# A change to a kernel

A Trainium2 kernel in Tile. Each change is traced through the code before it is run; then its result is given, and at the end why.

## The inputs

From the reference program:

~~~python
D_MODEL = 1024
BATCH = 1
SEQ = 1024
DEPTH = 1
EPS = 1e-6
POOL_WINDOWS = (2, 4, 8, 16)
N_POOL_GROUPS = len(POOL_WINDOWS)
POOL_WIDTH = D_MODEL // 2
POOL_GC = POOL_WIDTH // N_POOL_GROUPS
HEAD_DIM = 64
N_Q_HEADS = (D_MODEL // 2) // HEAD_DIM
N_KV_HEADS = 2
GROUP = N_Q_HEADS // N_KV_HEADS
ATTN_WIDTH = N_Q_HEADS * HEAD_DIM
KV_WIDTH = N_KV_HEADS * HEAD_DIM
WINDOW = 128
BLOCK = 128
NEG_INF = -1e30
ROPE_THETA = 500000.0
ROT_DIM = HEAD_DIM // 4
N_BRANCHES = 2
GATE_WIDTH = N_BRANCHES * D_MODEL
IN_SPLITS = (POOL_WIDTH, POOL_WIDTH + ATTN_WIDTH, POOL_WIDTH + ATTN_WIDTH + KV_WIDTH,
             POOL_WIDTH + ATTN_WIDTH + 2 * KV_WIDTH)
IN_WIDTH = POOL_WIDTH + ATTN_WIDTH + 2 * KV_WIDTH + GATE_WIDTH
D_FF = 4 * D_MODEL
kernel_name = "hybrid_pool_swa_sink_gated_block"
_drawn_inputs = setup_inputs
def setup_inputs(seed: int = 0) -> dict:
    key = jax.random.key(seed)
    ks = jax.random.split(key, 16)
    nrm = jax.random.normal
    f32 = jnp.float32
    def gain(k):
        return 1.0 + 0.1 * nrm(k, (DEPTH, D_MODEL), f32)
    return {
        "x": nrm(ks[0], (BATCH, SEQ, D_MODEL), f32),
        "g_mix_pre": gain(ks[1]),
        "w_in": nrm(ks[2], (DEPTH, D_MODEL, IN_WIDTH), f32) * D_MODEL ** -0.5,
        "b_in": 0.02 * nrm(ks[3], (DEPTH, IN_WIDTH), f32),
        "w_pool": nrm(ks[4], (DEPTH, N_POOL_GROUPS, POOL_GC, POOL_GC), f32) * POOL_GC ** -0.5,
        "pool_scale": 1.0 + 0.1 * nrm(ks[5], (DEPTH, POOL_WIDTH), f32),
        "attn_sinks": 0.5 * nrm(ks[6], (DEPTH, N_Q_HEADS), f32),
        "w_branch_pool": nrm(ks[7], (DEPTH, POOL_WIDTH, D_MODEL), f32) * POOL_WIDTH ** -0.5,
        "w_branch_attn": nrm(ks[8], (DEPTH, ATTN_WIDTH, D_MODEL), f32) * ATTN_WIDTH ** -0.5,
        "w_out": nrm(ks[9], (DEPTH, D_MODEL, D_MODEL), f32) * D_MODEL ** -0.5,
        "g_mix_post": gain(ks[10]),
        "g_mlp_pre": gain(ks[11]),
        "w_up": nrm(ks[12], (DEPTH, D_MODEL, D_FF), f32) * D_MODEL ** -0.5,
        "w_down": nrm(ks[13], (DEPTH, D_FF, D_MODEL), f32) * D_FF ** -0.5,
        "g_mlp_post": gain(ks[14]),
    }
def setup_inputs(seed=0):
    import zlib
    import numpy as np
    out = dict(_drawn_inputs(seed))
    spreads = {}
    factors = {'b_in': 3.3, 'attn_sinks': 8.0}
    for name, (base, spread) in spreads.items():
        noise = np.random.default_rng([zlib.crc32(name.encode()), seed]).standard_normal(out[name].shape)
        drawn = base * np.exp(spread * noise) if base else spread * noise
        out[name] = __import__('jax').numpy.asarray(drawn.astype(out[name].dtype))
    for name, factor in factors.items():
        out[name] = (out[name] * factor).astype(out[name].dtype)
    return out
~~~

## The kernel

This version passes the check below. Parts that the changes do not touch are left out, as marked.

~~~python
import numpy as np
from contextlib import ExitStack, nullcontext
import concourse.bass as bass
import concourse.tile as tile
from concourse import mybir
from concourse._compat import with_exitstack
F32 = mybir.dt.float32
F32R = mybir.dt.float32r
AF = mybir.ActivationFunctionType
ALU = mybir.AluOpType
AX = mybir.AxisListType
P = 128
S = 1024
D = 1024
NT = S // P
NK = D // P
# ... lines 17 to 19 left out
NH = 8
HD = 64
ROT = 16
THETA = 500000.0
F = 4096
NF = F // P
HEAD_ORDER = (0, 4, 1, 5, 2, 6, 3, 7)
# ... lines 27 to 44 stand in the diff
    cp = ctx.enter_context(tc.tile_pool(name="cp", bufs=1))
    bcp = ctx.enter_context(tc.tile_pool(name="bcp", bufs=2))
    st = ctx.enter_context(tc.tile_pool(name="st", bufs=3))
    wp = ctx.enter_context(tc.tile_pool(name="wp", bufs=6))
    sp = ctx.enter_context(tc.tile_pool(name="sp", bufs=3))
    psa_pool = tc.tile_pool(name="psa", bufs=1, space=bass.MemoryType.PSUM)
    psum = {"pool": psa_pool.__enter__(), "bufs": {"sc": 2, "mm": 4}}
    z_dram, y_dram, u_dram, s_dram = (spill[i:j] for i, j in ((0, 16), (16, 20), (20, 24), (24, 28)))
    cnt = [0]
    def nm(s):
        cnt[0] += 1
        return f"{s}_{cnt[0]}"
    def stage(shape):
        return st.tile([P] + shape, F32, tag="st", name=nm("st"))
    def wslot(shape):
        return wp.tile([P] + shape, F32R, tag="wh", name=nm("wh"))
    yp_pool = tc.tile_pool(name="yy", bufs=4, side="right")
    yy = yp_pool.__enter__()
    ga_ = ctx.enter_context(tc.tile_pool(name="ga", bufs=6))
    ap_pool = tc.tile_pool(name="ap", bufs=1)
    ap_ = ap_pool.__enter__()
    def at(tag, bufs, shape, dt=F32):
        return ap_.tile([P] + shape, dt, tag=tag, name=nm(tag), bufs=bufs)
    def bank(tag, shape=None):
        return psum["pool"].tile([P] + (shape or [512]), F32, tag=tag, name=nm(tag), bufs=psum["bufs"][tag])
    def small(n=8, tag="sm"):
        return sp.tile([P, n], F32, tag=tag, name=nm(tag))
    def flat(t):
        return t.rearrange("p a b -> p (a b)")
    def f32(ap):
        return ap.bitcast(F32)
    def split(hi, lo, src, eng=dve, first=None):
        if first is None:
            act.copy(hi, src)
        else:
            first.tensor_copy(hi, src)
        return eng.tensor_tensor(lo, src, f32(hi), ALU.subtract)
    def rsqrt(out_r, sums, n):
        s = small()
        act.activation(s[:, :n], sums, AF.Sqrt, scale=1.0 / D, bias=eps)
        ms = small()
        dve.tensor_scalar(ms[:, :n], sums, 1.0 / D, EPS, ALU.mult, ALU.add)
        r = small()
        dve.reciprocal(r[:, :n], s[:, :n])
        t = small()
        if n == 1:
            dve.scalar_tensor_tensor(t[:, :1], r[:, :1], r[:, :1], ms[:, :1], ALU.mult, ALU.mult)
        else:
            dve.tensor_tensor(t[:, :n], r[:, :n], r[:, :n], ALU.mult)
            dve.tensor_tensor(t[:, :n], t[:, :n], ms[:, :n], ALU.mult)
        dve.tensor_scalar(t[:, :n], t[:, :n], -0.5, 1.5, ALU.mult, ALU.add)
        dve.tensor_tensor(out_r, r[:, :n], t[:, :n], ALU.mult)
# ... lines 97 to 116 left out
    cst = cp.tile([P, C_N], F32, name="cst")
    vec = cp.tile([P, V_N], F32, name="vec")
    snk = cp.tile([P, NH], F32, name="snk")
    nsnk = cp.tile([P, NH], F32, name="nsnk")
    r1 = cp.tile([P, NT], F32, name="r1")
    eps = cp.tile([P, 1], F32, name="eps")
    zeros = nc.const_aps.tensor(0.0, [P, 512], F32).bitcast(F32R)
    ws_first = stage([768])
    nc.scalar.dma_start(ws_first[:, :512], w_qkv[0][:, :512])
    dve.memset(eps, EPS)
    pad = sp.tile([P, 32], F32, name="pad", bufs=1)
    dve.memset(pad, NEG)
    warm = small(1, "warm")
    act.activation(warm, eps, AF.Identity)
    ident = cst[:, C_ID:C_ID + P]
    from_prev = cst[:, C_MASK:C_MASK + P].bitcast(mybir.dt.uint32)
    own_t = cst[:, C_MASK + P:C_MASK + 2 * P]
    neg = pad[:, :1]
    def bcast(src, n):
        t = bcp.tile([P, 1024], F32, tag="bc", name=nm("bc"))
        nc.sync.dma_start(t[:, :n], src.unsqueeze(0).broadcast_to([P, n]))
        return t
    xpool = tc.tile_pool(name="xp", bufs=16, side="right", reuse_waits="tile")
# ... lines 140 to 223 stand in the diff
        a, b = pre[h] = stage([2, 2, 256]), stage([2, 2, 256])
        for t, c in ((a, 0), (b, 2)):
            for i in range(2):
                nc.sync.dma_start(t[:, i].rearrange("p m (k n) -> p m k n", n=P),
                                  w_ba[4 * h + i:4 * h + i + 3:2, :, c:c + 2, :].rearrange("m p k n -> p m k n"))
    def presum(h):
        (a11, a21), (a12, a22) = ([flat(t[:, i]) for i in range(2)] for t in pre[h])
# ... lines 231 to 239 left out
    def presum_store(h):
        a, b = pre.pop(h)
        for j, t in enumerate((b[:, 1], a[:, 0], b[:, 0], a[:, 1])):
            nc.sync.dma_start(s_dram[2 * h:2 * h + 2, :, 256 * j:256 * j + 256].rearrange("m p c -> p m c"), t)
    presum_load(0)
    khi = at("khi", 1, [S], F32R)
# ... lines 246 to 298 stand in the diff
    def wide(ap):
        return ap.unsqueeze(1).unsqueeze(1).broadcast_to([P, 2, 2, P])
    def score_all(n):
        for g in range(2):
            score(n, g)
    def score(n, g):
        qt = qts[n]
        k0 = max(n - 1, 0) * P
        nk = 2 * P if n else P
        if g == 0:
            scores[n] = at("s8", 3, [2, 4, P])
        s4 = scores[n][:, :, 2 * g:2 * g + 2, :]
        sb = bank("sc", [2, 2, 256])
        for i in range(2):
            m = 2 * g + i
            for j, (qx, kx) in enumerate(((0, klo), (1, khi), (0, khi))):
                for kv in range(2):
                    r = slice(kv * HD, (kv + 1) * HD)
                    pe.matmul(sb[:, kv, i, :nk], qt[r, qx, m * P:(m + 1) * P], kx[r, k0:k0 + nk],
                              start=j == 0, stop=j == 2)
        act.copy(s4, sb[:, :, :, nk - P:nk])
        prev[n, g] = s4, sb[:, :, :, :P] if n else wide(neg)
    prev, soft = {}, {}
    def score_prev(n, g):
        s4, other = prev.pop((n, g))
        dve.copy_predicated(s4, wide(from_prev), other)
    def softmax_max(n):
        s8 = scores[n].rearrange("p a b k -> p (a b) k")
        nmx, es, den = (sp.tile([P, NH], F32, tag=t, name=nm(t)) for t in ("nmx", "es", "den"))
        dve.tensor_reduce(nmx, s8, AX.X, ALU.max)
# ... lines 329 to 331 left out
    def softmax_exp(n, heads):
        s8, nmx, es, den = soft[n]
# ... lines 334 to 337 left out
    def softmax_scale(n):
        s8, nmx, es, den = soft.pop(n)
# ... lines 340 to 343 left out
    def attend_t(n):
        s8 = scores.pop(n)
        pt = [at("s4", 4, [NH, P], F32R) for _ in range(2)]
        bs = bank("sc", [2, 4, P])
        for kv in range(2):
            for m in range(4):
                pe.transpose(bs[:, kv, m], s8[:, kv, m], ident)
        split(*(flat(t) for t in pt), bs.rearrange("p a b k -> p (a b k)"))
        probs[n] = pt, None
    def attend_own(n):
        if n:
            pt = probs[n][0]
            pc = [at("s4", 4, [NH, P], F32R) for _ in range(2)]
            for t, s in zip(pc, pt):
                dve.tensor_tensor(t, f32(s), own_t.unsqueeze(1).broadcast_to([P, NH, P]), ALU.mult)
            probs[n] = pt, pc
    WINDOW = ((HD, 0), (3 * HD, 4 * HD))
    def attend_v(n):
        pt, pc = probs.pop(n)
        yt = yy.tile([P, 2, 512], F32, tag="y", name=nm("yt"))
        vp = ((vs[n - 1], pt), (dvs[n], pc)) if n else ((vs[0], pt),)
        yb = bank("sc", [2, 512])
        mms = [(kv, v, p, ph) for v, p in vp for ph in range(2) for kv in range(2)]
        for j, (kv, v, p, ph) in enumerate(mms):
            c = WINDOW[kv][ph]
            pe.matmul(yb[:, kv], v[:, c:c + P], p[ph][:, 4 * kv:4 * kv + 4].rearrange("p i q -> p (i q)"),
                      start=j < 2, stop=j >= len(mms) - 2)
        act.copy(flat(yt), flat(yb))
        for kv in range(2):
            attend_store(nc.sync, n, yt, kv, kv)
        halves[n] = yt
    halves = {}
    def attend_store(q, n, yt, kv, h, **how):
        q.dma_start(y_dram[:, kv * HD:(kv + 1) * HD, n * P:(n + 1) * P].rearrange("m p q -> p m q"),
                    yt[h * HD:(h + 1) * HD, kv, :].rearrange("p (m q) -> p m q", q=P), **how)
    def attend_sum(n):
# ... lines 380 to 390 stand in the diff
        hi, lo = wslot(shape), wslot(shape)
        split(hi, lo, ws)
        return hi, lo
    def mm_fm(bs, whi, wlo, rhs, nk):
        for k in range(nk):
            for th in range(2):
                for hl in range(2):
                    pe.matmul(bs[th], whi[:, k, :], rhs(k, hl, th), start=k == 0 and hl == 0, stop=False)
            for th in range(2):
                pe.matmul(bs[th], wlo[:, k, :], rhs(k, 0, th), start=False, stop=k == nk - 1)
    def xr(k, hl, th):
        return xs_[k][th][:, hl, :]
    OPERAND = {1: "B11", 2: "B21", 3: "B22", 4: "T4", 5: "T1", 6: "T2", 7: "T3"}
    class Pairs:
        def __init__(self, src, big, result, close_first, close0, close1, close_third):
            self.src, self.big, self.result = src, big, result
# ... lines 407 to 411 left out
        def load(self, f, t=None):
            t = stage([NK, P]) if t is None else t
            nc.sync.dma_start(t, self.src[f])
            self.raw[f] = t
        def operand(self, p, i):
            r0, r1_ = self.raw[2 * p], self.raw.get(2 * p + 1)
            if i in (5, 6, 3):
                if p not in self.sums:
                    self.sums[p] = ga_.tile([P, 2, 4, P], F32, tag="ga", name=nm("ws"))
                    dve.tensor_tensor(self.sums[p][:, 0], r1_[:, :4], r1_[:, 4:], ALU.add)
                src, s2 = self.sums[p][:, 0], self.sums[p][:, 1]
                if i == 6:
                    dve.tensor_tensor(s2, src, r0[:, :4], ALU.subtract)
                    src = s2
                elif i == 3:
                    src = r0[:, 4:]
                    dve.tensor_tensor(src, src, s2, ALU.subtract)
            elif i == 7:
                src = r0[:, :4]
                dve.tensor_tensor(src, r0[:, :4], r1_[:, :4], ALU.subtract)
            else:
                src = r0[:, :4] if i == 1 else r0[:, 4:] if i == 2 else r1_[:, 4:]
# ... lines 434 to 436 left out
        def both(self, p, i, j, src, tile_):
            hi, lo = tile_([2, 4, P]), tile_([2, 4, P])
# ... lines 439 to 442 left out
            t = self.sums[p] = ga_.tile([P, 2, 4, P], F32, tag="ga", name=nm("ws"))
# ... lines 444 to 457 left out
        def mm(self, b, p, i, kts=range(4), after=False):
# ... lines 459 to 472 left out
        def start(self, p, b, src=None):
# ... lines 474 to 534 left out
    def ar(shape):
        return ga_.tile([P] + shape, F32R, tag="ga", name=nm("ar"))
    def half(p, i):
        if i == 1:
            gt.f0[p] = ga_.tile([P, S], F32, tag="ga", name=nm("f0"))
        f, b = gt.f0[p], bank("mm")
        for kt in range(4):
# ... lines 542 to 548 left out
            yield 3 * 0.227
        act.copy(f[:, 512:] if i == 1 else f[:, :512], b)
        if i == 2:
            nc.sync.dma_start(f_spill(p), gt.f0.pop(p))
    def load_wb(gi):
        ws = stage([D])
        nc.sync.dma_start(ws, w_bp[gi])
        sc = vec[:, V_PS + gi:V_PS + gi + 1]
        def high():
            wb[gi] = wslot([D]), wslot([D])
            act.activation(wb[gi][0], ws, AF.Identity, scale=sc)
        def low():
            dve.scalar_tensor_tensor(wb[gi][1], ws, sc, f32(wb[gi][0]), ALU.mult, ALU.subtract)
        (lazy if gi > 1 else between[0]).extend((high, low))
    def wb_mm(gi):
        whi, wlo = wb[gi]
        t = ga_.tile([P, D], F32, tag="ga", name=nm("wt"))
        bs = [bank("mm") for _ in range(2)]
        for dj, b in enumerate(bs):
            if dj:
                yield 3 * 0.227
            for j, (ph, w) in enumerate(((0, whi), (1, whi), (0, wlo))):
                pe.matmul(b, wpts[0][:, ph, gi, :], w[:, dj * 512:(dj + 1) * 512], start=j == 0, stop=j == 2)
        for dj, b in enumerate(bs):
            act.copy(t[:, dj * 512:(dj + 1) * 512], b)
        nc.sync.dma_start(wbp_dram[:, :, gi, :].rearrange("m c n -> c m n"), t.rearrange("c (m n) -> c m n", n=P))
        yield 3 * 0.227
    wpts = []
    spilled = (8, 9, 0, 1, 2, 3, 4, 5)
# ... lines 578 to 603 stand in the diff
            if j == 0:
                between[0].append(lambda: gt.operand(*steps[1]))
                between[0].append(lambda: gt.operand(*steps[2]))
            between[0].append(lambda j=j: gt.operand(*steps[j + 3]))
            if i == 1:
                gt.load(2 * steps[j + 4][0])
# ... lines 610 to 612 left out
            yield from half(p, i)
            if j % 4 == 3:
                flush(lazy)
                yield from wb_mm(gi)
    stream = others()
    owed = [0.0]
    def fill(t):
        owed[0] += t
        while owed[0] > 0:
            c = next(stream, None)
            if c is None:
                owed[0] = 0.0
                return
            owed[0] -= c
    chains = {}
    def chain_start(gi):
        f = chains[gi][0]
        act.activation(f, f, AF.Identity, bias=vec[:, V_BU + gi:V_BU + gi + 1])
        chains[gi] = f, 1
    def chain_steps(gis):
        for gi in gis:
            f, step = chains[gi]
            w = WINDOWS[gi]
            if gi % 2 == 0:
                t = g32([S])
# ... lines 638 to 644 stand in the diff
            dve.tensor_copy(t[:, :step], f[:, :step])
            if step == 1:
                chain_u.append((gi, f))
            chains[gi] = t, 2 * step
    chain_u = []
    def chain_neg():
        if chain_u:
            gi, f = chain_u.pop(0)
            act.activation(f, f, AF.Identity, scale=-1.0 * WINDOWS[gi])
            nc.scalar.dma_start(u_dram[gi], f)
    pool_raw = {}
    def pool_diff(gi):
        w, (t, step) = WINDOWS[gi], chains.pop(gi)
        dve.scalar_tensor_tensor(t[:, :w - 1], t[:, :w - 1], 1.0 * w, cst[:, C_CNT:C_CNT + w - 1], ALU.mult, ALU.mult)
        nc.gpsimd.dma_start(t, u_dram[gi], accum_op=ALU.add)
        pool_raw[gi] = t
    def pool_split(gi, tile_):
        hi, lo = ysp[gi] = [flat(tile_([2, 512])) for _ in range(2)]
        t, r = pool_raw.pop(gi), 1.0 / WINDOWS[gi]
        act.activation(hi, t, AF.Identity, scale=r)
        dve.scalar_tensor_tensor(lo, t, r, f32(hi), ALU.mult, ALU.subtract)
    def gate_first(f, b):
        act.copy(f, b)
    def gate_close(m, f):
        gate_finish(m, f)
    def gate_finish(m, f):
        dve.tensor_tensor(f, f, rb, ALU.mult)
# ... lines 672 to 676 left out
        act.activation(f, f, AF.Sigmoid, bias=vec[:, V_BG + m:V_BG + m + 1])
# ... lines 678 to 682 left out
    def gate_result():
        return flat(yy.tile([P, 2, 512], F32, tag="y", name=nm("z")))
# ... lines 685 to 687 left out
    def load_x(kt, place):
        for k in (kt, 4 + kt):
            t = place()
            nc.sync.dma_start(t, xt[k])
            raw_x.setdefault(kt, []).append(t)
    def scale_gate(kt):
        a = raw_x[kt][0]
        act.activation(a, a, AF.Identity, scale=vec[:, V_G + kt:V_G + kt + 1])
    def sum_gate(kt):
        gb = vec[:, V_G + 4 + kt:V_G + 5 + kt]
        a0, a1, b0, b1 = (t[:, th * 512:(th + 1) * 512] for t in raw_x[kt] for th in range(2))
# ... lines 699 to 702 left out
    def split_gate(kt, place):
        for names, src in zip((("T1", "T3"), ("T4", "T2")), raw_x.pop(kt)):
            hi, lo = place(), place()
            split(flat(hi), flat(lo), src)
            for i, n in enumerate(names):
                gt.X[n][kt] = hi[:, i, :], lo[:, i, :]
    for kt in range(4):
        for n, (k, th) in (("B11", (kt, 0)), ("B21", (4 + kt, 0)), ("B22", (4 + kt, 1))):
# ... lines 711 to 744 stand in the diff
        softmax_exp(0, range(3, 8))
        score_prev(1, 0)
# ... lines 747 to 753 stand in the diff
        wpts.append(wpt)
        fill(3.7)
        for n in range(NT):
            attend_t(n)
            attend_own(n)
            if n == 0:
                presum(1)
            flush(due[0])
            if n + 1 < NT:
                early = 1.0 if n > 2 else 0.0
                softmax_exp(n + 1, range(4))
                fill(early)
                softmax_exp(n + 1, range(4, 8))
# ... lines 767 to 772 stand in the diff
                hurry[0] = False
            else:
                fill(4.0)
                split_gate(0, lambda: xp.tile([P, 2, 512], F32R, tag="x", name=nm("T")))
            if n == 6:
                scale_gate(0)
# ... lines 779 to 784 left out
            hurry[0] = n < NT - 3
            fill(1.2 if n < NT - 1 else 0.0)
            hurry[0] = False
            if n + 2 < NT:
                score_all(n + 2)
                if n == 0:
                    presum(1)
                score_prev(n + 2, 0)
                score_prev(n + 2, 1)
            if n == 2:
# ... lines 795 to 804 stand in the diff
            if n + 2 < NT:
                softmax_max(n + 2)
            if n:
                attend_sum(n - 1)
        gt.sums56(8)
        gt.sums37(8)
        fill(1e3)
# ... lines 812 to 816 left out
        attend_sum(NT - 1)
    ap_pool.__exit__(None, None, None)
    psa_pool.__exit__(None, None, None)
    psum["pool"] = ctx.enter_context(tc.tile_pool(name="ps", bufs=4, space=bass.MemoryType.PSUM,
                                                reuse_waits="tile"))
    psum["bufs"] = {"at": 4, "mm": 4}
    gp_pool = tc.tile_pool(name="gp", bufs=17, reuse_waits="tile")
# ... lines 824 to 828 left out
    def g_place():
        return g32([S])
    def load_f0(p):
        f = gt.f0[p] = ga_.tile([P, S], F32, tag="ga", name=nm("f0")) if 1 <= p <= 7 else g32([S])
# ... lines 833 to 835 left out
    def xp_tile(shape):
        return xp.tile([P] + shape, F32R, tag="x", name=nm("wx"))
# ... lines 838 to 840 left out
    with tc.manual_schedule(engines={mybir.EngineType.PE, mybir.EngineType.DVE, mybir.EngineType.Activation,
                                     mybir.EngineType.SP}):
        load_x(1, g_place)
        load_x(2, g_place)
        gt.m1(6, bank("mm"), ga_.tile([P, S], F32, tag="ga", name=nm("f0")))
        gt.split37(8, wslot)
        gt.split56(8, wslot)
        gt.m1(7, bank("mm"), ga_.tile([P, S], F32, tag="ga", name=nm("f0")))
# ... lines 849 to 912 left out
    def attn_lo(name, o):
        hi, lo = attn[name]
# ... lines 915 to 922 left out
        act.activation(flat(t), flat(t), AF.Identity, scale=-1.0)
# ... lines 924 to 928 left out
    def yp_tile(shape):
        return xp.tile([P] + shape, F32R, tag="x", name=nm("yp"))
# ... lines 931 to 936 left out
    with tc.manual_schedule(engines=MANUAL):
# ... lines 938 to 942 left out
        gt.mm(gt.chain[0], 0, 6, after=True)
# ... lines 944 to 949 left out
        gt.mm(gt.chain[0], 0, 7, after=True)
# ... lines 951 to 1024 left out
        hi = wslot([NK, P])
        act.copy(flat(hi), flat(ba_sums[p]))
        ba_sums[p] = ba_sums[p], hi
    def ba_sums_lo(p):
        q, hi = ba_sums.pop(p)
        lo = wslot([NK, P])
        dve.tensor_tensor(flat(lo), flat(q), flat(f32(hi)), ALU.subtract)
        ba_put(p, (5, 6, 3, 7), hi, lo)
    def ba_mm(b, p, i, after=False):
# ... lines 1034 to 1044 left out
        ba_mm(b, p, 2, after=True)
        dve.tensor_tensor(z[:, U], z[:, U], b, ALU.mult)
    def ba_m6(p):
        ba_f[p] = ga_.tile([P, S], F32, tag="ga", name=nm("fv"))
# ... lines 1049 to 1061 left out
        ba_mm(b, p, 4, after=True)
# ... lines 1063 to 1065 left out
        ba_mm(b, p, 3, after=True)
        dve.tensor_tensor(f, f, b, ALU.add)
        dve.tensor_tensor(z[:, V], z[:, V], f, ALU.mult)
    with tc.manual_schedule(engines=MANUAL):
# ... lines 1070 to 1080 left out
        gt.mm(c, 6, 4, after=True)
# ... lines 1082 to 1084 left out
        gt.mm(e, 6, 3, after=True)
# ... lines 1086 to 1100 left out
        gt.mm(b7, 7, 4, after=True)
# ... lines 1102 to 1108 left out
        gt.mm(b5, 7, 3, after=True)
# ... lines 1110 to 1161 left out
        act.activation(dst, src, AF.Identity, scale=-1.0)
# ... lines 1163 to 1166 left out
    def merged(m):
        zp = zm[m]
        first, second = zp[:, :512], zp[:, 512:]
        if m < 4:
            if m % 2 == 0:
                s3raw.append(ga_.tile([P, 2, 512], F32, tag="ga", name=nm("s3")))
# ... lines 1173 to 1180 left out
    def sum4(k):
        first = zm[4 + k][:, :512]
# ... lines 1183 to 1185 left out
    def wo_split(name, c, src, tile_):
        hi, lo = tile_(name + "h"), tile_(name + "l")
# ... lines 1188 to 1199 left out
    def wo_early(name):
        return yy.tile([P, D], F32R, tag="y", name=nm(name))
    def wraw(shape):
        return wp.tile([P] + shape, F32, tag="wh", name=nm("qr"))
# ... lines 1204 to 1214 left out
        for th in range(2):
# ... lines 1216 to 1220 left out
    with tc.manual_schedule(engines=MANUAL):
# ... lines 1222 to 1251 left out
    xqpool = tc.tile_pool(name="xq", bufs=4, side="right", reuse_waits="tile")
    xq = xqpool.__enter__()
    opool = tc.tile_pool(name="wo", bufs=12, side="right", reuse_waits="tile")
# ... lines 1255 to 1258 left out
    junk_b = bcp.tile([P, D], F32, tag="bc", name="junk_b")
# ... lines 1260 to 1273 left out
    def wo_mm(bs, a, w, after=False):
# ... lines 1275 to 1330 left out
        tmp = ga_.tile([P, 2, 512], F32, tag="ga", name=nm("tt"))
# ... lines 1332 to 1334 left out
        act.activation(t3, b12, AF.Identity, scale=g1)
# ... lines 1336 to 1344 left out
    def both_splits(n1, n2, kt, src):
        hi, lo = (yy.tile([P, 2, 512], F32R, tag="y", name=nm(n1)) if kt == 0 else
                  fp.tile([P, 2, 512], F32R, tag="T", name=nm(n1)) for _ in range(2))
# ... lines 1348 to 1355 left out
    def up_close0(m, f):
        act.activation(f[:, 512:], f[:, 512:], AF.Relu)
        act.activation(f, f, AF.Square)
        def store():
# ... lines 1360 to 1363 left out
            s4 = (g32([S]) if m < 2 * NF0 else bcp.tile([P, S], F32, tag="bc", name=nm("s4")))
# ... lines 1365 to 1388 left out
            else:
                q.dma_start(fd[:, 0, :], f[:, :512])
                hi, lo = g[:, :512], f[:, 512:]
# ... lines 1392 to 1394 left out
            def last_part():
                hi, lo = s4[:, :512], s4[:, 512:]
# ... lines 1397 to 1425 left out
    with tc.manual_schedule(engines=MANUAL):
# ... lines 1427 to 1443 left out
        def s12(k):
            hi, lo = gr([D]), gr([D])
# ... lines 1446 to 1482 left out
    with tc.manual_schedule(engines={mybir.EngineType.PE}):
# ... lines 1484 to 1536 left out
    fpool = tc.tile_pool(name="fp", bufs=12, side="right", reuse_waits="tile")
# ... lines 1538 to 1552 left out
        up.m1(p, bank("mm"), bcp.tile([P, S], F32, tag="bc", name=nm("f0")) if p < 6 else None)
# ... lines 1554 to 1556 left out
    with tc.manual_schedule(engines={mybir.EngineType.PE}):
# ... lines 1558 to 1616 left out
    up.rest(0, ga_.tile([P, S], F32, tag="ga", name="f1_first"), b6, b7, bank("at"), done=(6, 7),
            b4=bank("mm"))
    for p in range(1, NP):
        first = p < NF0
# ... lines 1621 to 1670 left out
    rpool = tc.tile_pool(name="rp", bufs=16, side="right", reuse_waits="tile")
    rp = rpool.__enter__()
    dl = ctx.enter_context(tc.tile_pool(name="dl", bufs=16, reuse_waits="tile"))
# ... lines 1674 to 1690 left out
    def later(name, s_):
# ... lines 1692 to 1742 left out
        tt = res["T", s_] = (bcp.tile([P, 4, 256], F32, tag="bc", name=nm("T")) if s_ == NS - 1 else
                             dl.tile([P, 4, 256], F32, tag="x", name=nm("T"), bufs=9))
# ... lines 1745 to 1761 left out
    PARTS = {1: (0, 0, 2, 0), 2: (0, 2, 2, 2), 3: (1, 2, 2, 3), 4: (0, 3, 3, 3), 5: (1, 0, 3, 0), 6: (1, 1, 3, 2),
# ... lines 1763 to 1767 left out
    def quarters_mm(i, s_):
# ... lines 1769 to 1778 left out
        for q in order:
            fs, fk, ws, wk = PARTS[q]
# ... lines 1781 to 1802 left out
    def down_mm(i, s_, bs, after, order, last=(NS - 1, 1)):
# ... lines 1804 to 1810 left out
        squared.append(act.activation(junk, v, AF.Square, scale=ROOT_D, accum_out=sq[:, dj, n:n + 1]))
# ... lines 1812 to 1901 left out
        for name, first, n in LOADS:
# ... lines 1903 to 1938 left out
    def down_step(j, i, s_):
# ... lines 1940 to 1975 left out
        for t in range(4):
            if i == 1:
                act.copy(u[t], bs[t])
            elif i == 2:
                act.copy(c11[t], bs[t])
            elif i == 4:
                n = 4 + t
                late = [(s2, k2, t2) for s2, t2 in LATE_ORDER[t] for k2 in range(2)]
                if t == 3:
                    down_mm(i, s_, bs, False, late[:-2], late[-3])
                    with tc.manual_schedule(engines=CORE):
# ... lines 1987 to 1994 left out
    with tc.manual_schedule(engines={mybir.EngineType.DVE}):
        for j in range(1, AHEAD):
            operands(*steps[j])
        for j, step in enumerate(steps[:-1]):
            down_step(j, *step)
    down_step(len(steps) - 1, *steps[-1])
    rpool.__exit__(None, None, None)
def _layout(inputs):
    a = {k: np.asarray(v) for k, v in inputs.items()}
# ... lines 2004 to 2011 stand in the diff
    x = a["x"][0]
    consts = np.zeros((P, C_N), f)
    consts[:, C_ID:C_ID + P] = np.eye(P, dtype=f)
    consts[:, C_MASK:C_MASK + P] = np.triu(np.ones((P, P), f), 1)
# ... lines 2016 to 2023 stand in the diff
        b_in[:512].reshape(4, P).T,
# ... lines 2025 to 2030 stand in the diff
        ("x", x.reshape(NT, P, D)),
# ... lines 2032 to 2042 stand in the diff
        ("w_bp", a["w_branch_pool"][0].reshape(4, P, D)),
        ("w_ba", fm(a["w_branch_attn"][0].reshape(NH, HD, D)[list(HEAD_ORDER)].reshape(512, D), 8)),
        ("w_o", a["w_out"][0].reshape(NK, P, D)),
        ("w_up", fm(a["w_up"][0], NF)),
        ("w_dn", a["w_down"][0].reshape(NF, P, D)),
    ]
def kernel(**inputs):
# ... lines 2050 to 2053 left out
    for name, arr in _layout(inputs):
        arrays[f"in_{name}_dram"] = np.ascontiguousarray(arr)
        args.append(nc.dram_tensor(f"in_{name}_dram", arr.shape, F32, kind="ExternalInput").ap())
    x1 = nc.dram_tensor("x1_dram", (NT, P, D), F32, kind="Internal").ap()
    spill = nc.dram_tensor("spill_dram", (28, P, S), F32, kind="Internal").ap()
    wbp = nc.dram_tensor("wbp_dram", (8, P, 4, P), F32, kind="Internal").ap()
    fd = nc.dram_tensor("f_dram", (NF // 2, P, 9, 512), F32, kind="Internal").ap()
    out = nc.dram_tensor("out_0_dram", (NT, P, D), F32, kind="ExternalOutput").ap()
    with tile.TileContext(nc) as tc:
        block_kernel(tc, *args, x1, spill, wbp, fd, out)
    r = run_bass_kernel_spmd(nc, [arrays], core_ids=[0])
    return r.results[0]["out_0_dram"].reshape(1, S, D)
~~~

## The check

Each version is built for the chip and then run in the instruction-level simulator with its race detector on. The run must end, and the outputs must be finite and agree with the reference within bounds. A version can fail by a data race, a semaphore race, a deadlock, NaN or inf, wrong values, a read of memory that it has not written, or a refusal by the build. The simulator fills memory that was never written with NaN and refuses most reads of bytes that still belong to an earlier tile. Tile gives a tile its slot at its first write; tiles of one tag take their slots in the order in which the code first writes them, while other ready work may be reordered; a deadlock over slots is found when the kernel is built.

## Change 1, to the kernel above

~~~diff
--- before.py
+++ after.py
@@ -27,18 +27,17 @@
 PASSES = ((0, 0), (0, 1), (1, 0))
 C_ID = 0
 C_MASK = C_ID + P
-C_COS = C_MASK + 2 * P
-C_SIN = C_COS + NT * 8
-C_CNT = C_SIN + NT * 8
+C_CNT = C_MASK + 2 * P
 C_N = C_CNT + 16
 V_G = 0
 V_BU = V_G + 8
 V_BG = V_BU + 4
 V_PS = V_BG + 16
 V_ONE = V_PS + 4
-V_N = V_ONE + 1
+V_BQ = V_ONE + 1
+V_N = V_BQ + 6
 @with_exitstack
-def block_kernel(ctx: ExitStack, tc, xt, x, consts, vecs, sinks, b_qkv, g_post, g_mlp, g_mlp_post,
+def block_kernel(ctx: ExitStack, tc, xt, x, consts, vecs, sinks, rot, g_post, g_mlp, g_mlp_post,
                  w_qkv, w_u, w_g, w_pool, w_bp, w_ba, w_o, w_up, w_dn, x1_dram, spill, wbp_dram, f_dram, out):
     nc = tc.nc
     act, dve, pool, pe = nc.scalar, nc.vector, nc.gpsimd, nc.tensor
@@ -140,84 +139,90 @@
     xp = xpool.__enter__()
     xs_ = []
     wq, wkv = [], []
-    def mm_q(n, k, bq):
-        for j, (xh, h) in enumerate(PASSES):
-            pe.matmul(bq, xs_[k][n // 4][:, xh, n % 4 * P:(n % 4 + 1) * P], wq[k][:, h, :],
-                      start=k == 0 and j == 0, stop=k == NK - 1 and j == 2)
-    def bkv_of(n):
-        return bkv[n // 2 * 2][:, n % 2, :] if n < 4 else bkv[n][:, 0, :]
-    def mm_kv(n, k, joint=False):
-        for j, (xh, h) in enumerate(PASSES):
-            pe.matmul(bkv_of(n), xs_[k][n // 4][:, xh, n % 4 * P:(n % 4 + 1) * P],
-                      wkv[k // 2][:, h, k % 2, :], start=k == 0 and j == 0 and not (joint and n % 2),
-                      stop=k == NK - 1 and j == 2 and not (joint and n % 2 == 0))
-    bq01, bq23 = bank("sc", [2, 512]), bank("sc", [2, 512])
-    bq = {0: bq01[:, 0, :], 1: bq01[:, 1, :], 2: bq23[:, 0, :], 3: bq23[:, 1, :]}
+    def w_in_of(f, k, h):
+        return wq[k][:, h, f * P:(f + 1) * P] if f < 4 else wkv[k // 2][:, h, k % 2, (f - 4) * P:(f - 3) * P]
+    def mm_in(f, th, k, a=0, b=512):
+        for j, (wh, xh) in enumerate(PASSES):
+            pe.matmul(b_in[f, th][:, a:b], w_in_of(f, k, wh), xs_[k][th][:, xh, a:b],
+                      start=k == 0 and j == 0 and a == 0, stop=k == NK - 1 and j == 2)
+    b_in = {}
+    for f in (0, 2):
+        t = bank("sc", [2, 512])
+        b_in[f, 0], b_in[f + 1, 0] = t[:, 0, :], t[:, 1, :]
     bz = bank("mm")
-    bkv = {0: bank("mm", [2, 256]), 2: bank("mm", [2, 256])}
+    for f in (4, 5):
+        b_in[f, 0] = bank("mm")
     for j in range(9):
         pe.matmul(bz, zeros[:, :P], zeros, start=j == 0, stop=j == 8)
-    def scaled(t, xs, gk, th, a, b):
-        src = xs[:, th * 512 + a:th * 512 + b]
-        act.activation(t[:, 0, a:b], src, AF.Identity, scale=gk)
-        dve.scalar_tensor_tensor(t[:, 1, a:b], src, gk, f32(t[:, 0, a:b]), ALU.mult, ALU.subtract)
-    later = []
-    ssq = small()
-    def square_row(n):
-        t = at(*(("qkv", 3) if n % 2 == 0 else ("s4", 4)), [S])
+    def scaled(k, th, xs, a=0, b=512):
+        t, gk = xs_[k][th], vec[:, V_G + k:V_G + k + 1]
+        act.activation(t[:, 0, a:b], xs[:, a:b], AF.Identity, scale=gk)
+        dve.scalar_tensor_tensor(t[:, 1, a:b], xs[:, a:b], gk, f32(t[:, 0, a:b]), ALU.mult, ALU.subtract)
+    ssq = sp.tile([P, NT], F32, name="ssq", bufs=1)
+    def square_row(n, t):
         nc.sync.dma_start(t, x[n])
         act.activation(t, t, AF.Square, accum_out=ssq[:, n:n + 1])
-    for k in range(NK):
-        xs = at("s4", 4, [S])
-        ws = stage([768]) if k else ws_first
-        if k < 2:
+    rb = bcp.tile([P, 1024], F32, tag="bc", name="rb_all")
+    tv = bcp.tile([P, 1024], F32, tag="bc", name="tv")
+    def make_rb(th):
+        c, n = slice(th * 512, (th + 1) * 512), slice(4 * th, 4 * th + 4)
+        rsqrt(r1[:, n], ssq[:, n], 4)
+        row = z_dram[0][0][c]
+        nc.gpsimd.dma_start(row.rearrange("(n p) -> p n", p=P), r1[:, n])
+        nc.gpsimd.dma_start(rb[:, c], row.unsqueeze(0).broadcast_to([P, 512]))
+    with tc.manual_schedule(engines={mybir.EngineType.PE}):
+        for k in range(NK):
+            if k % 2 == 0:
+                xs = at("s4", 4, [S])
+                wkv.append(ga_.tile([P, 2, 2, 256], F32R, tag="ga", name=nm("wkv")))
+            xk = xs[:, k % 2 * 512:(k % 2 + 1) * 512]
+            ws = stage([768]) if k else ws_first
             if k == 0:
                 nc.sync.dma_start(vec, vecs)
-            for a, b in ((0, 256), (256, 512)) if k == 0 else ((0, 512),):
-                nc.sync.dma_start(xs[:, a:b], xt[k][:, a:b])
-            if k:
+                for a, b in ((0, 256), (256, 512)):
+                    nc.sync.dma_start(xk[:, a:b], xt[k][:, a:b])
+                nc.sync.dma_start(ws[:, 512:], w_qkv[k][:, 512:])
+            else:
+                nc.sync.dma_start(xk, xt[k][:, :512])
                 nc.sync.dma_start(ws, w_qkv[k])
+            xs_.append([xp.tile([P, 2, 512], F32R, tag="x", name=nm("x")) for _ in range(2)])
+            q = wslot([2, 512]) if k < 6 else ga_.tile([P, 2, 512], F32R, tag="ga", name=nm("wq"))
+            kv = wkv[-1]
+            wq.append(q)
+            if k == 0:
+                split(q[:, 0, :], q[:, 1, :], ws[:, :512], first=dve)
+                scaled(k, 0, xk, 0, 256)
+                scaled(k, 0, xk, 256, 512)
             else:
-                nc.sync.dma_start(ws[:, 512:], w_qkv[k][:, 512:])
-            later.append((k, xs))
-        else:
-            nc.sync.dma_start(xs, xt[k])
-            nc.sync.dma_start(ws, w_qkv[k])
-            if k == 2:
-                for i, t in later:
-                    nc.sync.dma_start(t[:, 512:], xt[i][:, 512:])
-        halves_ = [xp.tile([P, 2, 512], F32R, tag="x", name=nm("x")) for _ in range(2)]
-        gk = vec[:, V_G + k:V_G + k + 1]
-        q = wslot([2, 512]) if k < 6 else ga_.tile([P, 2, 512], F32R, tag="ga", name=nm("wq"))
-        if k % 2 == 0:
-            wkv.append(ga_.tile([P, 2, 2, 256], F32R, tag="ga", name=nm("wkv")))
-        kv = wkv[-1]
-        first = k == 0
-        if first:
-            split(q[:, 0, :], q[:, 1, :], ws[:, :512], first=dve)
-        for a, b in ((0, 256), (256, 512)) if first else ((0, 512),):
-            scaled(halves_[0], xs, gk, 0, a, b)
-        if not first:
-            split(q[:, 0, :], q[:, 1, :], ws[:, :512])
-        split(kv[:, 0, k % 2, :], kv[:, 1, k % 2, :], ws[:, 512:])
-        if k >= 2:
-            scaled(halves_[1], xs, gk, 1, 0, 512)
-        xs_.append(halves_)
-        wq.append(q)
+                scaled(k, 0, xk)
+                split(q[:, 0, :], q[:, 1, :], ws[:, :512])
+            split(kv[:, 0, k % 2, :], kv[:, 1, k % 2, :], ws[:, 512:])
+            if k == 0:
+                for a in (0, 256):
+                    for f in range(4):
+                        mm_in(f, 0, k, a, a + 256)
+            elif k < 6:
+                for f in range(4):
+                    mm_in(f, 0, k)
+            if k < 6:
+                for f in (4, 5):
+                    mm_in(f, 0, k)
+        for f in (4, 5, 0, 1, 2, 3):
+            for k in (6, 7):
+                mm_in(f, 0, k)
         for n in range(4):
-            mm_q(n, k, bq[n])
-        for n in range(4):
-            mm_kv(n, k, joint=True)
-        if k == 2:
-            for i, t in later:
-                scaled(xs_[i][1], t, vec[:, V_G + i:V_G + i + 1], 1, 0, 512)
-        if k >= 5:
-            square_row(k - 5)
-    for n in range(3, NT):
-        square_row(n)
+            square_row(n, at("qkv", 3, [S]) if n < 3 else at("s4", 4, [S]))
+        make_rb(0)
+        for k in range(NK):
+            if k % 2 == 0:
+                xs = flat(yy.tile([P, 2, 512], F32, tag="y", name=nm("xs")))
+            nc.sync.dma_start(xs[:, k % 2 * 512:(k % 2 + 1) * 512], xt[k][:, 512:])
+            scaled(k, 1, xs[:, k % 2 * 512:(k % 2 + 1) * 512])
+        for n in range(4, NT):
+            square_row(n, at("s8", 3, [2, 4, P]).rearrange("p a b k -> p (a b k)") if n < 7 else at("s4", 4, [S]))
+        make_rb(1)
     nc.sync.dma_start(cst, consts)
     nc.sync.dma_start(snk, sinks.unsqueeze(0).broadcast_to([P, NH]))
-    bq_b = bcast(b_qkv, 768)
     dve.tensor_scalar(nsnk, snk, -1.0, None, ALU.mult)
     pre = {}
     def presum_load(h):
@@ -246,53 +251,68 @@
     klo = at("klo", 1, [S], F32R)
     vs, dvs = {}, {}
     qts = {}
-    tfs = {}
-    def tf_of(n):
-        if n not in tfs:
-            tfs[n] = flat(yy.tile([P, 2, 512], F32, tag="y", name=nm("tf"))) if n in (2, 3, 7) else at("qkv", 3, [1024])
-        return tfs[n]
-    def pre_q(n):
-        dve.scalar_tensor_tensor(tf_of(n)[:, :512], bq[n], r1[:, n:n + 1], bq_b[:, :512], ALU.mult, ALU.add)
-    def pre_kv(n):
-        dve.scalar_tensor_tensor(tf_of(n)[:, 512:768], bkv_of(n), r1[:, n:n + 1], bq_b[:, 512:768], ALU.mult, ALU.add)
-    def rotate(n):
-        tf = tf_of(n)
-        t = tf[:, :768].rearrange("p (h d) -> p h d", d=HD)
-        c = cst[:, C_COS + 8 * n:C_COS + 8 * n + 8].unsqueeze(1).unsqueeze(1).broadcast_to([P, 10, 2, 8])
-        s = cst[:, C_SIN + 8 * n:C_SIN + 8 * n + 8].unsqueeze(1).unsqueeze(1).broadcast_to([P, 10, 2, 8])
-        rot = t[:, :10, :ROT].rearrange("p h (a b) -> p h a b", a=2)
-        a = tf[:, 768:928].rearrange("p (h a b) -> p h a b", a=2, b=8)
-        b = sp.tile([P, 10, 2, 8], F32, tag="rb", name=nm("rb"), bufs=1)
-        eng = pool if n else dve
-        eng.tensor_tensor(a, rot, c, ALU.mult)
-        eng.tensor_tensor(b, rot, s, ALU.mult)
-        eng.tensor_tensor(rot[:, :, 0, :], a[:, :, 0, :], b[:, :, 1, :], ALU.subtract)
-        eng.tensor_tensor(rot[:, :, 1, :], a[:, :, 1, :], b[:, :, 0, :], ALU.add)
-    vfs = {}
+    raw_r, raw_q = {}, {}
+    def raw_in(f, th):
+        if f == 4:
+            raw_r[th] = at("qkv", 3, [2, 512])
+        elif f == 0:
+            raw_q[th] = [yy.tile([P, 2, 512], F32, tag="y", name=nm("q")) if th else at("qkv", 3, [2, 512])]
+        elif f == 2:
+            raw_q[th].append(at("qkv", 3, [2, 512]))
+    def raw_of(f, th):
+        return raw_r[th][:, f - 4, :] if f > 3 else raw_q[th][f // 2][:, f % 2, :]
+    def close_in(f, th):
+        raw_in(f, th)
+        t = raw_of(f, th)
+        dve.tensor_tensor(t, b_in.pop((f, th)), rb[:, th * 512:(th + 1) * 512], ALU.mult)
+        act.activation(t, t, AF.Identity, bias=vec[:, V_BQ + f:V_BQ + f + 1])
+    NR = 80
+    tables, turned, raw_k = {}, {}, {}
+    def load_table(th):
+        tables[th] = at("s4", 4, [2, 512])
+        nc.sync.dma_start(tables[th][:NR], rot[th])
+    def turn(th, eng):
+        t, tab = raw_r[th][:NR], tables.pop(th)
+        turned[th] = [at("s4", 4, [2, 512])[:NR] for _ in range(2)]
+        for i, o in enumerate(turned[th]):
+            eng.tensor_tensor(o, t, tab[:NR, i, :].unsqueeze(1).broadcast_to([NR, 2, 512]), ALU.mult)
+    def turn_end(th, eng):
+        t, (a, b) = raw_r[th][:NR], turned.pop(th)
+        eng.tensor_tensor(t[:, 0], a[:, 0], b[:, 1], ALU.subtract)
+        eng.tensor_tensor(t[:, 1], a[:, 1], b[:, 0], ALU.add)
+    MOVES = ((0, 0, 16, 56), (1, 0, 8, 48), (1, 8, 16, 72))
+    def rows_in(q, th, dst, m):
+        for i, a, b, to in MOVES:
+            q.dma_start(dst[to:to + b - a], raw_r[th][16 * m + a:16 * m + b, i, :])
+    def keys_rest(q, th):
+        t = raw_k[th] = at("s4", 4, [2, 512])[:, 0, :]
+        q.dma_start(t[:48], raw_r[th][NR:, 0, :])
+        q.dma_start(t[NR:], raw_r[th][NR:, 1, :])
+    def values_out(q, th, m):
+        q.dma_start(tv[32 * m:32 * m + 32, th * 512:(th + 1) * 512], raw_of(m, th)[48:80])
+    def split_k(th):
+        c = slice(th * 512, (th + 1) * 512)
+        split(khi[:, c], klo[:, c], raw_k.pop(th))
     def split_v(src, tag, bufs):
         t = at(tag, bufs, [6, HD], F32R)
         pool.memset(f32(t[:, ::5, :]), 0.0)
         split(t[:, 1::3, :], t[:, 2:4, :], src, pool, pool)
         return flat(t)
-    def post_qkv(n):
-        tf = tfs.pop(n)
-        t = tf[:, :768].rearrange("p (h d) -> p h d", d=HD)
-        bt, bk = bank("mm"), bank("mm")
-        for m in range(4):
-            pe.transpose(bt[:, m * P:(m + 1) * P], tf[:, m * P:(m + 1) * P], ident)
-        pe.transpose(bk[:, :P], tf[:, 512:640], ident)
-        qt = at("qt", 2, [2, 512], F32R)
-        split(qt[:, 0, :], qt[:, 1, :], bt)
-        ks = slice(n * P, (n + 1) * P)
-        split(khi[:, ks], klo[:, ks], bk[:, :P])
-        qts[n] = qt
-        vf = at("vf", 3, [2, HD])
-        pool.tensor_copy(vf, t[:, 10:12, :])
-        vfs[n] = vf
+    def split_q(n):
+        qt = qts[n] = at("qt", 2, [2, 512], F32R)
+        for i, src in enumerate(raw_q[n // 4]):
+            hi, lo = (qt[:, h, i * 256:(i + 1) * 256].rearrange("p (m k) -> p m k", k=P) for h in range(2))
+            split(hi, lo, src[:, :, n % 4 * P:(n % 4 + 1) * P])
+    def post_v(n):
+        b = bank("mm")
+        t = tv[:, n * P:(n + 1) * P]
+        pe.transpose(b[:, :P], t, ident)
+        act.copy(t, b[:, :P])
+        vf, old = (tv[:, i * P:(i + 1) * P].rearrange("p (h d) -> p h d", d=HD) for i in (n, max(n - 1, 0)))
         vs[n] = split_v(vf, "v", 4)
         if n:
             dv = at("df", 1, [2, HD])
-            pool.tensor_tensor(dv, vf, vfs.pop(n - 1), ALU.subtract)
+            pool.tensor_tensor(dv, vf, old, ALU.subtract)
             dvs[n] = split_v(dv, "dv", 3)
     scores = {}
     SCALE = HD ** -0.5
@@ -380,11 +400,6 @@
         yt = halves.pop(n)
         for kv in range(2):
             attend_store(nc.gpsimd, n, yt, kv, 1 - kv, accum_op=ALU.add)
-    rb = bcp.tile([P, 1024], F32, tag="bc", name="rb_all")
-    def make_rb():
-        row = z_dram[0][0]
-        nc.sync.dma_start(row.rearrange("(n p) -> p n", p=P), r1)
-        nc.sync.dma_start(rb, row.unsqueeze(0).broadcast_to([P, S]))
     def load_w(src, shape):
         ws = stage(shape)
         nc.sync.dma_start(ws, src)
@@ -578,26 +593,27 @@
     def f_spill(p):
         return u_dram[2 * p - 16] if p > 7 else z_dram[2 * p]
     def others():
-        for n in range(4, NT):
-            bq[n] = bank("mm")
+        for f in (4, 5, 0, 1, 2, 3):
+            b_in[f, 1] = bank("mm")
             for k in range(NK):
-                mm_q(n, k, bq[n])
-                if n == NT - 1 and k == 3:
+                mm_in(f, 1, k)
+                if f == 3 and k == 3:
                     flush(between[0])
                     flush(between[1])
                 if k == NK - 1:
-                    pre_q(n)
+                    close_in(f, 1)
+                    if f == 5:
+                        keys_rest(nc.sync, 1)
+                        turn(1, pool)
+                        turn_end(1, pool)
+                        rows_in(nc.sync, 1, raw_k[1], 4)
+                    elif f < 4:
+                        values_out(nc.sync, 1, f)
+                        rows_in(nc.sync, 1, raw_of(f, 1), f)
                 yield 3 * 0.227
-            if n == 5:
+            if f == 2:
                 gt.load(2 * spilled[0])
                 between[0].append(lambda: gt.operand(spilled[0], 1))
-            bkv[n] = bank("mm", [1, 256])
-            for k in range(NK):
-                mm_kv(n, k)
-                if k == NK - 1:
-                    pre_kv(n)
-                    rotate(n)
-                yield 3 * 0.12
         gt.load(2 * spilled[1])
         steps = [(p, i) for p in spilled + (6, 7) for i in (1, 2)]
         for j, (p, i) in enumerate(steps[:16]):
@@ -638,7 +654,7 @@
             elif 2 * step < w:
                 t = ga_.tile([P, S], F32, tag="ga", name=nm("t"))
             elif gi == 1:
-                t = bq_b
+                t = tv
             else:
                 t = gate_result()
             dve.tensor_tensor(t[:, step:], f[:, step:], f[:, :S - step], ALU.add)
@@ -711,34 +727,41 @@
             gt.X[n][kt] = xs_[k][th]
     LOW, HIGH = range(4), range(4, 8)
     with tc.manual_schedule(engines={mybir.EngineType.PE, mybir.EngineType.DVE, mybir.EngineType.Activation}):
-        rsqrt(r1, ssq[:, :NT], NT)
-        make_rb()
+        load_table(0)
+        close_in(4, 0)
+        close_in(5, 0)
+        turn(0, dve)
+        keys_rest(nc.sync, 0)
+        load_table(1)
+        for m in (0, 1):
+            close_in(m, 0)
+            values_out(nc.scalar, 0, m)
+        turn_end(0, dve)
+        rows_in(nc.sync, 0, raw_k[0], 4)
+        for m in (2, 3):
+            close_in(m, 0)
+            values_out(nc.scalar, 0, m)
+        for m in (0, 1):
+            rows_in(nc.sync, 0, raw_of(m, 0), m)
+        for m in (2, 3):
+            rows_in(nc.scalar, 0, raw_of(m, 0), m)
         act.activation(warm, r1[:, :1], AF.Exp)
-        for n in range(4):
-            pre_kv(n)
-        pre_q(0)
-        rotate(0)
-        fill(5.7)
-        pre_q(1)
-        rotate(1)
-        pre_q(2)
-        rotate(2)
-        pre_q(3)
-        rotate(3)
-        post_qkv(0)
-        fill(3.2)
+        fill(5.4)
+        split_k(0)
+        split_q(0)
+        fill(3.4)
         score_all(0)
         presum(0)
         score_prev(0, 0)
         score_prev(0, 1)
         softmax_max(0)
-        fill(1.7)
-        post_qkv(1)
+        post_v(0)
+        split_q(1)
+        fill(2.2)
         presum(0)
         wps = stage([4, P])
         nc.sync.dma_start(wps, w_pool)
         presum_load(1)
-        fill(0.7)
         softmax_exp(0, range(3))
         fill(2.5)
         score_all(1)
@@ -747,7 +770,7 @@
         score_prev(1, 1)
         fill(0.7)
         softmax_scale(0)
-        post_qkv(2)
+        post_v(1)
         softmax_max(1)
         wpt = yy.tile([P, 2, 4, P], F32R, tag="y", name="wpt")
         split(wpt[:, 0], wpt[:, 1], wps)
@@ -767,6 +790,8 @@
                 softmax_scale(n + 1)
                 if n != 2:
                     flush(lazy)
+                if n + 2 < NT:
+                    split_q(n + 2)
                 fill((5.0 if n == 1 else 4.4) - early)
                 hurry[0] = True
                 fill(1.4)
@@ -795,10 +820,11 @@
                 flush(lazy)
             flush(due[1])
             fill({5: 2.0, 6: 2.6, 7: 0.0}.get(n, 0.6))
-            if n + 3 < NT:
-                post_qkv(n + 3)
+            if n + 2 < NT:
+                post_v(n + 2)
             if n == 4:
                 load_x(0, lambda: at("qkv", 3, [S]))
+            if n == 5:
                 gt.load(16, at("qkv", 3, [NK, P]))
             if n == 6:
                 gt.load(17, yy.tile([P, NK, P], F32, tag="y", name="r17"))
@@ -2004,8 +2030,14 @@
     f = np.float32
     c = np.ascontiguousarray
     w_in, b_in = a["w_in"][0], a["b_in"][0]
-    q = w_in[:, 512:1024].reshape(D, NH, HD)[:, HEAD_ORDER, :].reshape(D, 512)
-    bq = b_in[512:1024].reshape(NH, HD)[list(HEAD_ORDER)].reshape(512)
+    def tiles(w):
+        q, k, v = w[:, :512].reshape(-1, NH, HD), w[:, 512:640].reshape(-1, 2, HD), w[:, 640:]
+        ts = [np.concatenate([q[:, m, ROT:], v[:, 32 * m:32 * m + 32], q[:, 4 + m, ROT:]], axis=1) for m in range(4)]
+        h = ROT // 2
+        for g, (i, j) in enumerate(((slice(0, h), slice(h, ROT)), (slice(h, ROT), slice(0, h)))):
+            ts.append(np.concatenate([p for m in range(4) for p in (q[:, m, i], q[:, 4 + m, j])]
+                                     + [k[:, 0, i], k[:, 1, j], k[:, g, ROT:]], axis=1))
+        return np.concatenate(ts, axis=1)
     def fm(w, nm_):
         kk = w.shape[0] // P
         return c(w.reshape(kk, P, nm_, P).transpose(2, 1, 0, 3))
@@ -2016,8 +2048,9 @@
     consts[:, C_MASK + P:C_MASK + 2 * P] = np.triu(np.ones((P, P), f))
     inv = f(THETA) ** (-np.arange(0, ROT, 2, dtype=f) / f(ROT))
     ang = np.arange(S, dtype=f)[:, None] * inv[None, :].astype(f)
-    for col, t in ((C_COS, np.cos(ang)), (C_SIN, np.sin(ang))):
-        consts[:, col:col + NT * 8] = t.reshape(NT, P, 8).transpose(1, 0, 2).reshape(P, NT * 8)
+    cos, sin = (np.tile(t(ang).T, (10, 1)).astype(f) for t in (np.cos, np.sin))
+    sin *= np.where(np.arange(80) // 8 % 2, f(-1.0), f(1.0))[:, None]
+    rot = np.stack([np.stack([t[:, 512 * i:512 * i + 512] for t in (cos, sin)], axis=1) for i in range(2)])
     consts[:, C_CNT:C_CNT + 16] = (f(1.0) / np.arange(1, 17, dtype=f))[None, :]
     vecs = np.concatenate([
         a["g_mix_pre"][0].reshape(8, P).T,
@@ -2025,6 +2058,7 @@
         b_in[1280:].reshape(16, P).T,
         a["pool_scale"][0].reshape(4, P).T,
         np.ones((P, 1), f),
+        tiles(b_in[None, 512:1280]).reshape(6, P).T,
     ], axis=1)
     return [
         ("xt", c(x.T).reshape(NK, P, S)),
@@ -2032,11 +2066,11 @@
         ("consts", consts),
         ("vecs", c(vecs)),
         ("sinks", c(a["attn_sinks"][0])),
-        ("b_qkv", c(np.concatenate([bq, b_in[1024:1280]]))),
+        ("rot", c(rot)),
         ("g_post", a["g_mix_post"][0]),
         ("g_mlp", a["g_mlp_pre"][0]),
         ("g_mlp_post", a["g_mlp_post"][0]),
-        ("w_qkv", c(np.concatenate([q, w_in[:, 1024:1280]], axis=1)).reshape(NK, P, 768)),
+        ("w_qkv", c(tiles(w_in[:, 512:1280])).reshape(NK, P, 768)),
         ("w_u", fm(w_in[:, :512], 4)),
         ("w_g", fm(w_in[:, 1280:], 16)),
         ("w_pool", c(a["w_pool"][0].transpose(2, 0, 1))),
~~~

### Trace

1. The hunks in order.
- Constants: `C_COS`/`C_SIN` go, and `V_BQ` adds 6 columns to `vec`. The `b_qkv` argument becomes `rot`.
- Front end: `mm_in` computes feature-major tiles. `b_in` takes both `sc` tiles and two `mm` banks. `ssq`, `rb` and `tv` (tag `bc`) are new, and `make_rb` runs once per half. The x halves use `s4` and `y` slots.
- Middle: `close_in`, `load_table`, `turn`, `turn_end`, `rows_in`, `keys_rest`, `values_out`, `split_k`, `split_q` and `post_v` replace `pre_q`, `rotate` and `post_qkv`. Tags include `qkv`, `s4`, `y`, `qt`.
- The old `rb`/`make_rb` is removed. `others()` streams f = 4, 5, 0..3 for half 1. The gi 1 chain uses `tv`.
- Prologue and attention loop: new calls and fill amounts.
- `_layout`: `tiles`, `rot`, a bias column block, permuted `w_qkv`.

2. Layout. Tile m has head m dims 16..63 in rows 0-47, v channels 32m..32m+31 in rows 48-79, and head 4+m dims 16..63 in rows 80-127: 48+32+48 = 128. Tile 4 has four 16-row query groups plus 16 key rows (80), then 48 rows of key head 0. Tile 5 is its partner, with key head 1. Six tiles make 768, and `vecs` grows 33 to 39 = `V_N`. `rot` is (2, 80, 2, 512), matching `tables[th][:NR]`.

3. Rotation. Even 8-row groups hold (x1, x2) with +sin: `a[:,0]-b[:,1]` gives x1 cos − x2 sin, and `a[:,1]+b[:,0]` gives x2 cos + x1 sin. Odd groups hold (x2, x1) with −sin and give x2 cos + x1 sin and x1 cos − x2 sin. Both are the rotation. The signs close.

4. Do q and k rows agree after `MOVES`? Plane 0 rows 0-15 go to 56-71, and plane 1 rows 0-7 to 48-55 and 8-15 to 72-79. Head m ends with dims 16.., 8-15, 0-7 in rows 0-63; head 4+m has 8-15, 0-7, 16.. in rows 64-127. With m=4 the keys get the same rows, and `keys_rest` fills 0-47 and 80-127. The dot product pairs equal dimensions. Odd partition starts (48, 56, 72) occur only in DMAs; compute operands start at 0.

5. PSUM. `b_in[0..3,0]` fill two two-bank `sc` tiles; `bz` and f = 4, 5 take three of four `mm` banks. For k=0 the a=0 matmul has start, while a=256 has `start=False`. Is that a lost or stale sum? The Trainium skill's PSUM page says a first matmul clears the written-bits of the whole 2 KiB bank over the quadrants it writes, so columns 256-511 have clear bits and are overwritten. PE is under `manual_schedule`, so a=0 goes first. Closed.

6. Slots in the front end. `ga` holds four `wkv` plus `wq[6]` and `wq[7]`: 6 of 6. `wp` holds six, `x` sixteen. `s4` holds four half-0 x tiles, then row squares after release. `y` holds four half-1 tiles. `rsqrt` needs s, ms, r, t on three `sm` slots; s is dead after `reciprocal`, so t can enter. `bc` has two tiles, `rb` and `tv`, where `bq_b` and `rb` were.

7. `rb`. `make_rb(0)` writes `r1[:, 0:4]` to DRAM and reads 512 values back. `make_rb(1)` covers the other 512. Each `close_in(f, th)` reads only its own half. Every column has a writer.

8. `qkv` slots (3). Order: three squares, `raw_r[0]`, two `raw_q[0]`, `raw_r[1]`, `raw_q[1][1]`. Could `raw_q[1][1]` deadlock in manual order? Its first write, `close_in(2, 1)`, is stream item 40, drawn once the fills exceed 39·0.681 = 26.56. Visible fills are 5.4+3.4+2.2+2.5+0.7+3.7 = 17.9, then for n=0 0.0+4.4+1.4+1.2+0.6, giving 25.5. In n=1 `split_q(3)` stands before `fill(5.0)`, so `raw_q[0]` is finished with first. On the printed fills this closes, narrowly; lines 779 to 784 are left out.

9. `s4` slots (4) for half 1. Table 1, `raw_k[1]` and two turned tiles need four. `keys_rest(nc.sync, 1)` is in item 16, crossed above 10.2, in `fill(2.2)` at 11.0. `split_k(0)` came before, after `fill(5.4)`, so `raw_k[0]` is free. `turn_end(1, pool)` frees the turned pair. Then `rows_in(nc.sync, 1, raw_k[1], 4)` completes the raw keys of tokens 512-1023.

10. Who reads `raw_k[1]`, and who writes `khi[:, 512:]` and `klo[:, 512:]`? The old writer was `split(khi[:, ks], klo[:, ks], bk[:, :P])` in `post_qkv(n)`, for each n from 0 to 7; that is removed. The new writer is `split_k(th)`, with `c = slice(th * 512, (th + 1) * 512)`. Its calls in the diff: `split_k(0)` in the prologue. In `others()`, the f == 5 branch has `keys_rest`, `turn`, `turn_end`, `rows_in`, with no `split_k`. In the loop, the added calls are `split_q(n + 2)` and `post_v(n + 2)`. Neither function touches `khi`. The definition is new here, so an unchanged left-out line cannot be calling it. `split_k(1)` is never issued.

11. Which trips read these columns? `score(n, g)` uses `k0 = max(n - 1, 0) * P`, `nk = 2 * P`. n=0 reads 0-127; n=3 reads 256-511, all written. n=4 reads `kx[r, 384:640]`, so 512-639 have no writer. n=7 reads 768-1023, all unwritten. `score_all(n + 2)` reaches n=4 in loop trip n=2, on every schedule.

12. What lies in those bytes? `khi` and `klo` are bufs=1 tags in `ap` with no other user, so no other tile of the pool fills them. Those columns stay never-written, which the simulator holds as NaN. The matmul takes them as its moving operand. Values from an earlier use are not available to give finite numbers.

13. Remaining places. Values: `values_out` saves rows 48-79 into `tv` before `rows_in` overwrites them, in both halves. `post_v(n)` transposes a `tv` block and writes it back; `old` is block n−1, already transposed by `post_v(n-1)`. GpSimd reads only SBUF there. For n = 4, `post_v` runs in trip 2 at about 42 of fill, after f=3 closes (item 48, 32.0). `split_q(4)` stands in trip 2 before its 4.4 fill; fills to that point are 25.5+5.0+1.4+1.2+0.6 = 33.7, above 32.0, so `raw_q[1]` exists.

14. Weighing. The layout, rotation, banks and slots hold on the printed lines. The half-1 keys are prepared in `raw_k[1]` and never split into `khi`/`klo`. The first scores of block 4 therefore read SBUF columns that were never written, on every schedule. The kernel should build, as partial writes of a tile make no slot cycle, and should fail in simulation at that read. The same fault could be reported as NaN from the scores, which ranks second.

Verdict before the run: it reads memory that it has not written, or goes out of bounds (chance of passing: 3 in 100).

### Result

The version read memory that it had not written, or went out of bounds.

~~~text
RuntimeError: Attempt to read data for sbuf tensor klo_70_469 (id: 80) accessed memory that's partially uninitialized
~~~

## Trying a fix

Step 10 found this fault: `split_k(1)` is never issued. The message names `klo`, which `score` takes first (`j == 0`), and "partially uninitialized" fits step 11: columns 512-1023 have no writer. A repair must issue that call after `rows_in` fills `raw_k[1]` and before `score_all(4)`.

~~~diff
--- before.py
+++ after.py
@@ -823,4 +823,6 @@
             if n + 2 < NT:
                 post_v(n + 2)
+            if n == 0:
+                split_k(1)
             if n == 4:
                 load_x(0, lambda: at("qkv", 3, [S]))
~~~

The call stands at the end of trip 0, after the stream's f == 5 item and two trips before block 4's scores, so all `khi` and `klo` columns get a writer. The new risk is `s4`: `raw_k[1]` now lives through trip 0 beside the two `pt` tiles, three of four slots, and is free before trip 1 needs four. Left-out users of `s4`, or a later fault hidden so far, remain possible. Chance of passing: 86 in 100.

The patched version passed the check.

The pass confirms that `split_k(1)` was the missing writer; the patched version was not run on a chip. The patch cures the fault and keeps the whole change. It gives up one `s4` slot, held by `raw_k[1]` until the end of trip 0, and places a copy and a subtract in the ordered queues there. Another place is directly after `rows_in(nc.sync, 1, raw_k[1], 4)`; no run tried it.

## Why change 1 failed

The rule that decides the case is that a plain matmul may not read operand bytes that nothing has written; it comes from the check and its message. Before the change, the removed `split` in `post_qkv(n)` protected the reads: it wrote 128 columns for each n, so every block had its keys. By the code a chip would be harmed (not run): scores for queries from 512 on would use leftover SBUF bytes as keys.

The trace in hindsight. Steps 10 and 11 decided it. The message does not name the instruction, so that the block-4 scores made the read is likely: on the printed lines no earlier read of `klo` takes a column from 512 on.

Step 13's "at about 42 of fill" is slightly high: the fills are 25.5 + 8.2 + 7.6 = 41.3, still past the 32.0 needed, so its conclusion stands. Step 4's "compute operands start at 0" is false: in `score`, `r = slice(kv * HD, (kv + 1) * HD)` starts the matmul operands at partition 64 for kv=1. That line is unchanged and the patched version keeps it, so no fault follows.

Step 12's "no other user" rests on the printed lines, since parts are left out; the message confirms the unwritten bytes. Steps 8, 9 and 13 also rest on printed fills; the error came after the build, and the patched version builds and runs to the end, so the slots close. Its pass also supports the layout, signs and bank handling of steps 2 to 5. The trace named no second fault, and the run showed none.

To carry over. When a change replaces the writer of a tile, list every call of the new writer and compare the bytes that those calls write with the bytes that each reader takes.
